# A change to a kernel

A Trainium2 kernel in raw Bass. Each change is traced through the code before it is run; then its result is given, and at the end why.

## The inputs

From the reference program:

~~~python
D_MODEL = 1024
BATCH = 1
SEQ = 256
DEPTH = 1
GRID_W = 64
CTX_LEN = 256
RMS_EPS = 1e-6
SHORT_CONV = 3
D_HYENA = 512
HYENA_ORDER = 2
HYENA_EMB_BANDS = 16
HYENA_EMB_DIM = 1 + 2 * HYENA_EMB_BANDS
HYENA_FILTER_HIDDEN = 64
HYENA_DECAY_TARGET = 1e-2
HYENA_MIN_DECAY = math.log(HYENA_DECAY_TARGET) / 1.5
HYENA_MAX_DECAY = math.log(HYENA_DECAY_TARGET) / 0.3
MLSTM_HEADS = 4
MLSTM_HEAD_DIM = 128
D_MLSTM = MLSTM_HEADS * MLSTM_HEAD_DIM
MLSTM_CHUNK = 128
N_BRANCHES = 2
HY_COLS = (HYENA_ORDER + 1) * D_HYENA
ML_COLS = 4 * D_MLSTM
GATE_COLS = 4 * MLSTM_HEADS
MERGE_COLS = N_BRANCHES * D_MODEL
ML_START = HY_COLS
GATE_START = ML_START + ML_COLS
MERGE_START = GATE_START + GATE_COLS
D_IN_PROJ = MERGE_START + MERGE_COLS
N_EXPERTS = 16
EC_CAPACITY_FACTOR = 2
D_FF_EXPERT = 2 * D_MODEL
DEPTH_2 = 2
N_HEADS = 8
N_KV_HEADS = 2
HEAD_DIM = 64
GQA_GROUP = N_HEADS // N_KV_HEADS
ATTN_WIDTH = N_HEADS * HEAD_DIM
KV_WIDTH = N_KV_HEADS * HEAD_DIM
WINDOW = 128
def setup_inputs(seed=0):
    out = dict(first_inputs(seed))
    for name, value in second_inputs(seed + 1).items():
        if name != "x":
            out[name + "_2"] = value
    return out
def setup_inputs(seed=0):
    import zlib
    import numpy as np
    out = dict(_drawn_inputs(seed))
    spreads = {}
    factors = {'b_ada': 2.824,
     'norm_mix_g': 7.892,
     'norm_ffn_g': 39.789,
     'hy_f_b1': 8.0,
     'hy_f_b2': 6.321,
     'ml_norm_g': 200.0,
     'b_gate_2': 8.0,
     'attn_sink_2': 27.794,
     'ctx': 8.0,
     'c_ctx': 8.0,
     'b_in': 4.137,
     'ml_conv': 8.0}
    for name, (base, spread) in spreads.items():
        noise = np.random.default_rng([zlib.crc32(name.encode()), seed]).standard_normal(out[name].shape)
        drawn = base * np.exp(spread * noise) if base else spread * noise
        out[name] = __import__('jax').numpy.asarray(drawn.astype(out[name].dtype))
    for name, factor in factors.items():
        out[name] = (out[name] * factor).astype(out[name].dtype)
    return out
~~~

## The kernel

This version passes the check below. Parts that the changes do not touch are left out, as marked.

~~~python
from contextlib import ExitStack
import numpy as np
import concourse.bass as bass
from concourse import mybir
from concourse.alu_op_type import AluOpType as ALU
F32 = mybir.dt.float32
F32R = mybir.dt.float32r
U32 = mybir.dt.uint32
ACT = mybir.ActivationFunctionType
X = mybir.AxisListType.X
P = 128
D = 1024
KD = D // P
T = 256
TT = T // P
ROW = 64
HYC = 512
# ... lines 18 to 20 left out
H = 4
VW = P + 2
NE = 16
# ... lines 24 to 31 left out
RING = 8
SLOT = 2048
FIRST_SLOTS = 56
EXPERT_SLOTS = 24
LAYER_SLOTS = 88
N_SLOTS = FIRST_SLOTS + NE * EXPERT_SLOTS + LAYERS * LAYER_SLOTS
def offsets(*widths):
    at, out = 0, {}
    for name, n in widths:
        out[name] = at
        at += n
    return out, at
SPLITS = 3
FFN_SLOTS = [("up", 0), ("up", 1)]
for _i in range(1, FT // 2):
# ... lines 47 to 52 stand in the diff
                       ("f_b1", 1), ("f_b2", 1), ("b_gate", 4), ("not_first", 2), ("eps", 1), ("one", 1),
                       ("token", 2))
LCOLS, N_LCOLS = offsets(("norm", 24), ("b_gates", 16), ("pool_scale", 4), ("sink", 8), ("pool_w", 512))
# ... lines 56 to 58 left out
class Link:
    def __init__(self, eng, sem, trip=None, per_trip=0):
        self.eng, self.sem, self.trip, self.per_trip, self.n = eng, sem, trip, per_trip, 0
    def __call__(self, ins):
        self.n += 1
        ins.then_inc(self.sem, 1)
        self.eng.wait_ge(self.sem, self.n if self.trip is None else self.trip * self.per_trip + self.n)
    def close(self):
        assert self.trip is None or self.n == self.per_trip, self.n
class Region:
    def __init__(self, tensor, at, end):
        self.tensor, self.at, self.end = tensor, at, end
    def take(self, *dims):
        n = int(np.prod(dims))
        v = self.tensor[:, self.at:self.at + n]
        self.at += n
        assert self.at <= self.end, (self.at, self.end)
        if len(dims) == 2:
            return v.rearrange("p (a b) -> p a b", a=dims[0])
        if len(dims) == 3:
            return v.rearrange("p (a b c) -> p a b c", a=dims[0], b=dims[1])
        if len(dims) == 4:
            return v.rearrange("p (a b c d) -> p a b c d", a=dims[0], b=dims[1], c=dims[2])
        return v
def build(nc, d):
    with ExitStack() as ctx:
        def sb(name, shape, dt=F32):
            return ctx.enter_context(nc.sbuf_tensor(name, shape, dt))
        signals = {}
        def sig(name):
# ... lines 89 to 94 stand in the diff
        const = sb("const", [P, 2 * P + T])
# ... lines 96 to 101 stand in the diff
        mod1 = sb("mod1", [P, 2, KD])
        mod2 = sb("mod2", [P, KD])
        stat = sb("stat", [P, 3, 4])
        silu_c = sb("silu_c", [P, KD, 32])
        wgate = sb("wgate", [P, KD, 16])
        vbias = sb("vbias", [P, HYC])
        wrouter = sb("wrouter", [P, KD, NE])
        topi = sb("topi", [P, NE * 2], U32)
        fin_rows = sb("fin_rows", [P, D])
        WIDE = 21590
        with nc.sbuf_tensor("wide", [P, WIDE], F32) as wide:
            pass
        tabs2 = sb("tabs2", [P, N_TABS2])
        LATER = WIDE - N_TABS2
# ... lines 116 to 126 stand in the diff
        def col(name, i=0, n=1, rows=P):
            return cols[0:rows, COLS[name] + i:COLS[name] + i + n]
        def lcol(name, i=0, n=1):
            return lcols[:, LCOLS[name] + i:LCOLS[name] + i + n]
# ... lines 131 to 133 left out
        hT = area_h[:, :].rearrange("p (k t) -> p k t", k=KD)
# ... lines 135 to 159 left out
        turns = r.take(T)
# ... lines 161 to 201 left out
        scat = r.take(T)
# ... lines 203 to 227 stand in the diff
        poolm = tabs2[:, TABS2["pool"]:].rearrange("p (g s t) -> p g s t", g=4, s=TT)
        pool_w = lcols[:, LCOLS["pool_w"]:].rearrange("p (g e) -> p g e", g=4)
        block = ctx.enter_context(nc.Block())
        @block.sync
        def _(sp):
            sp.wait_ge(sig("filt_loaded"), 16)
            for s in range(RING):
                sp.dma_start(ring[:, s, :], d["stream"][s]).then_inc(sig(f"slot_loaded{s}"), 16)
            with sp.Fori(1, N_SLOTS // RING) as rev:
                for s in range(RING):
                    sp.wait_ge(sig("slot_used"), rev * RING + (s + 1 - RING))
                    sp.dma_start(ring[:, s, :], d["stream"][rev * RING + s]).then_inc(sig(f"slot_loaded{s}"), 16)
# ... lines 240 to 244 left out
        def _(act):
# ... lines 246 to 281 left out
            act.dma_start(vbias[:, :], d["vbias"]).then_inc(sig("vbias_loaded"), 16)
# ... lines 283 to 285 left out
            for k in range(0, KD, 2):
                act.wait_ge(sig("hT_ps"), k + 1)
                for s in range(2):
                    last = A.activation(hT[:, k, s * T:(s + 1) * T], ps[:, k, s * T:(s + 1) * T], ACT.Identity,
                                        scale=mod1[:, s, k:k + 1], bias=ada_cols[:, s, k:k + 1])
# ... lines 291 to 316 left out
            A.activation(lnb[0:H, :, :], lnb[0:H, :, :], ACT.Exp, scale=-1.0).then_inc(sig("gate_exps"), 1)
# ... lines 318 to 339 left out
            for h in range(H):
                act.wait_ge(sig("gaps_ready"), h + 1)
                A.activation(ee, ee, ACT.Exp, scale=-1.0).then_inc(sig("decay_ready"), 1)
# ... lines 343 to 350 left out
            for o in range(ORDERS):
# ... lines 352 to 354 left out
                A.copy(z_tok, ps[:, 4:6, :]).then_inc(sig("z_kept"), 1)
                if o == 0:
                    act.wait_ge(sig("hsum_ready"), 1)
                    A.activation(hstat, hstat, ACT.Sqrt, scale=1.0 / P, bias=col("eps")).then_inc(sig("hrms_ready"), 1)
# ... lines 359 to 362 left out
            A.copy(grow, ps[:, 4:6, :].rearrange("p b n -> p (b n)")).then_inc(sig("grow_ready"), 1)
# ... lines 364 to 366 left out
            for k in (0, 1, 4, 5):
                if k % 2 == 0:
                    act.wait_ge(sig("h2T_ps"), k // 2 + 1)
                A.activation(h2T[:, k, :], bank(k // 2)[:, (k % 2) * T:(k % 2 + 1) * T], ACT.Identity,
                             scale=mod2[:, k:k + 1], bias=ada_cols[:, 0, 24 + k:25 + k]).then_inc(sig("h2T_ready"), 1)
# ... lines 372 to 374 left out
            A.copy(grow2, ps[:, 0:2, :].rearrange("p b n -> p (b n)")).then_inc(sig("grow_ready"), 1)
            with act.Fori(0, NE) as e:
# ... lines 377 to 379 left out
                A.copy(ye, ps[:, 6:8, :].rearrange("p b n -> p (b n)")).then_inc(sig("ye_ready"), 1)
            root_mean_square(step, x_tok, sq, 0, sig("rms_ready"), sig("x2_ready"))
            before = step.n
            with act.Fori(0, LAYERS) as l:
                step = Link(act, sig("act_layer_step"), l, 6)
                act.wait_ge(sig("h_ready"), l * 3 * TT + 1)
# ... lines 386 to 424 stand in the diff
                            if i >= 2:
# ... lines 426 to 452 stand in the diff
                A.copy(q2T[:, 0:2, :], bank(0).rearrange("p (j t) -> p j t", j=2))
                A.copy(q2T[:, 2:4, :], bank(1).rearrange("p (j t) -> p j t", j=2))
                A.copy(k2T, bank(2)[:, 0:T]).then_inc(sig("qkT_kept"), 1)
                def exponentials(t):
                    act.wait_ge(sig("max_ready"), l * TT + t + 1)
                    for h in range(8):
                        A.activation(att[:, t, h, :], att[:, t, h, :], ACT.Exp, bias=mst[:, t, 2, h:h + 1],
# ... lines 460 to 474 left out
                A.copy(pooledT, ps[:, 2:4, :].rearrange("p b (j t) -> p (b j) t", j=2)).then_inc(sig("pooled_kept"), 1)
                gate(6)
# ... lines 477 to 490 stand in the diff
            step = Link(act, sig("act_step"))
            step.n = before
            root_mean_square(step, x_tok, sq, 0, sig("rms_ready"), sig("h_ready"), LAYERS * 3 * TT)
        @block.vector
        def _(dve):
            V = nc.vector
            step = Link(dve, sig("dve_step"))
# ... lines 498 to 538 left out
            def ada_row(r, b):
                dve.wait_ge(sig("ada_ps"), r + 1)
                V.tensor_tensor(ada_rows[:, r, :], bank(b), ada_rows[:, r, :], ALU.add).then_inc(sig("ada_row"), 1)
# ... lines 542 to 564 left out
            V.tensor_tensor(gates[0:H], gates[0:H], cols[0:H, COLS["b_gate"]:COLS["b_gate"] + 4].unsqueeze(2)
                            .broadcast_to([H, 4, 2 * T]), ALU.add).then_inc(sig("gates_biased"), 1)
            def short_conv(c, dst, taps, parts):
                dve.wait_ge(sig("unit_kept"), 1 + c + 1 if c < 8 else 1 + c + 4 + 1)
                width = sum(n * w for _, n, w in parts)
# ... lines 570 to 615 left out
            for t in range(2 * TT):
                dve.wait_ge(sig("v_ps"), t + 1)
                V.tensor_tensor(v_tok[:, t, :, 0:P], bank(4 + t).rearrange("p (h e) -> p h e", h=H),
                                vbias[:, :].rearrange("p (h e) -> p h e", h=H), ALU.add).then_inc(sig("v_kept"), 1)
# ... lines 620 to 673 left out
            V.tensor_reduce(hstat, hsq, X, ALU.add).then_inc(sig("hsum_ready"), 1)
# ... lines 675 to 704 left out
            for k in range(KD):
# ... lines 706 to 708 left out
                V.tensor_tensor(merge[:, k, 0, :], merge[:, k, 0, :], merge[:, k, 1, :],
                                ALU.add).then_inc(sig("merged"), 1)
# ... lines 711 to 713 left out
            for t in range(TT):
                dve.wait_ge(sig("mixed1_ps"), t + 1)
                step(V.tensor_tensor(gtmp[:, t, :], two_banks(4 + 2 * t), grow, ALU.mult))
                V.tensor_tensor(x_tok[:, t, :], x_tok[:, t, :], gtmp[:, t, :], ALU.add).then_inc(sig("x1_ready"), 1)
# ... lines 718 to 722 left out
            for k in (2, 3, 6, 7):
                if k % 2 == 0:
                    dve.wait_ge(sig("h2T_ps"), k // 2 + 1)
                V.tensor_scalar(h2T[:, k, :], bank(k // 2)[:, (k % 2) * T:(k % 2 + 1) * T], mod2[:, k:k + 1],
                                ada_cols[:, 0, 24 + k:25 + k], ALU.mult, ALU.add).then_inc(sig("h2T_ready_v"), 1)
# ... lines 728 to 730 left out
            V.tensor_tensor(aff, lg, esum.unsqueeze(2).broadcast_to([P, TT, NE]),
                            ALU.subtract).then_inc(sig("logits_ready"), 1)
# ... lines 733 to 748 left out
            V.tensor_copy(rep[0:NE, 1], topv[0:NE, :].unsqueeze(1).broadcast_to([NE, 4, CAP])).then_inc(sig("top_ready"), 1)
# ... lines 750 to 754 left out
            with dve.Fori(0, NE) as e:
# ... lines 756 to 760 left out
                V.tensor_tensor(xe, xe, ada_cols[:, 0, 24:32].unsqueeze(2).broadcast_to([P, KD, CAP]),
                                ALU.add).then_inc(sig("xe_ready"), 1)
# ... lines 763 to 772 left out
            for t in range(TT):
                step2(V.tensor_tensor(gtmp2[:, t, :], two_banks(2 * t), grow2, ALU.mult))
                V.tensor_tensor(x_tok[:, t, :], x_tok[:, t, :], gtmp2[:, t, :], ALU.add).then_inc(sig("x2_ready"), 1)
# ... lines 776 to 779 left out
                    V.scalar_tensor_tensor(x_tok[:, t, :], x_tok[:, t, :], stat[:, 0, t:t + 1], fin_rows[:, :],
                                           ALU.mult, ALU.mult).then_inc(done, 1)
# ... lines 782 to 818 stand in the diff
                            if i >= 4:
                                dve.wait_ge(sig("down_step"), (l * 2 + f) * DOWN_STEPS + (i - 4) // 2 + 1)
                            b = bank(4 + i % 4)[:, T:]
                            V.tensor_tensor(hid_hi[:, i % 4, :], b, sa2[:, i % 2, :], ALU.mult)
                            V.tensor_tensor(hid[:, i % 2, :], b, sa2[:, i % 2, :], ALU.mult).then_inc(sig("hid_mid"), 1)
# ... lines 824 to 837 stand in the diff
                def table(f):
                    return rope[:, f].unsqueeze(2).broadcast_to([P, TT, 10, 8])
                tmp = [rtmp[:, i].rearrange("p t (h c) -> p t h c", c=8) for i in range(4)]
# ... lines 841 to 845 left out
                V.tensor_tensor(q2, tmp[2], tmp[3], ALU.add).then_inc(sig("rope_ready"), 1)
                def scores(t):
# ... lines 848 to 850 left out
                    V.scalar_tensor_tensor(a, ps[:, 0:4, :].rearrange("p b (f k) -> p (b f) k", f=2), 0.125,
                                           amask[:, t, :].unsqueeze(1).broadcast_to([P, 8, T]),
                                           ALU.mult, ALU.add).then_inc(sig("scores_kept"), 1)
# ... lines 854 to 858 left out
                def probabilities(t):
                    dve.wait_ge(sig("att_exp"), l * TT + t + 1)
                    a = att[:, t, :, :]
                    m = mst[:, t, 0, :]
                    step(V.tensor_tensor(m, mst[:, t, 3, :], mst[:, t, 1, :], ALU.add))
                    step(V.reciprocal(m, m))
                    V.tensor_tensor(a, a, m.unsqueeze(2).broadcast_to([P, 8, T]),
                                    ALU.mult).then_inc(sig("att_ready"), 1)
                def keep_att(c):
# ... lines 868 to 889 stand in the diff
                                    ALU.add).then_inc(sig("h_ready"), 1)
# ... lines 891 to 895 left out
        def _(pe):
            M = nc.tensor
            pending = [0]
            def mm(out, lhsT, rhs, start=True, stop=True, ready=None, free=0, **more):
                ins = M.matmul(out, lhsT, rhs, start=start, stop=stop, **more)
                pending[0] += free
                if ready is not None:
                    ins.then_inc(ready, 1)
                elif pending[0]:
                    ins.then_inc(sig("slot_used"), pending[0])
                    pending[0] = 0
            def turn(out, src, rows=P, ready=None):
# ... lines 908 to 910 left out
                elif pending[0]:
                    ins.then_inc(sig("slot_used"), pending[0])
                    pending[0] = 0
            def slot(n, turns=0):
                pe.wait_ge(sig(f"slot_loaded{n % RING}"), (turns + n // RING) * 16 + 16)
                return ring[:, n % RING, :]
# ... lines 917 to 980 left out
            def features(units, at, width):
                for i, n in enumerate(units):
                    w = slot(at + i // 2)
                    b = unit_bank(n)
                    for k in range(KD):
                        a = (i % 2) * 1024 + k * P
                        mm(b[:, 0:width], w[:, a:a + P], hT[:, k, 0:width], start=k == 0, stop=k == KD - 1,
                           free=int(k == KD - 1 and i % 2 == 1), ready=sig("unit_ready") if k == KD - 1 else None)
            features(range(1, 5), 8, 2 * T)
            features(range(5, 9), 10, T)
            for t in range(2 * TT):
                for k in range(KD):
                    w = slot(12 + k // 4)
                    a = (k % 4) * 512
                    mm(bank(4 + t), hT[:, k, t * P:(t + 1) * P], w[:, a:a + 512], start=k == 0, stop=k == KD - 1,
                       free=int(t == 3 and k % 4 == 3), ready=sig("v_ps") if k == KD - 1 else None)
# ... lines 997 to 1000 left out
            for n, (rows, off) in enumerate(((g_in, 0), (lnb, 0), (lnb, T), (g_in, T))):
                for s in range(2):
                    for t in range(TT):
                        a = off + t * P
                        at = (n * 4 + s * 2 + t) * H
# ... lines 1006 to 1059 left out
            def merge_units(*units):
                for n in units:
# ... lines 1062 to 1064 left out
                    for k in range(KD):
                        a = ((n - 33) % 2) * 1024 + k * P
                        last = k == KD - 1
                        mm(bank(6 + n % 2)[:, 0:T], w[:, a:a + P], hT[:, k, 0:T], start=k == 0, stop=last,
                           free=int(last and n % 2 == 0), ready=sig("unit_ready") if last else None)
# ... lines 1070 to 1110 left out
            def branches(at, turns, bank_of, kept, ya, yb, ready):
                for k in range(KD):
                    w = slot(at + k // 2, turns)
                    kept(k)
                    b = bank_of(k)
                    for g, y in enumerate((ya, yb)):
                        for i in range(4):
                            a = (k % 2) * 1024 + g * 512 + i * P
                            last = g == 1 and i == 3
                            mm(b[:, g * T:(g + 1) * T], w[:, a:a + P], y(i), start=i == 0, stop=i == 3,
                               free=int(last and k % 2 == 1), ready=ready if last else None)
# ... lines 1122 to 1126 left out
            def token_out(at, turns, banks, x, tiles, ready):
                for i in range(tiles // 2):
                    w = slot(at + i, turns)
                    for t in range(TT):
                        for j in range(2):
                            k = 2 * i + j
                            src = x(k)
                            for c in range(2):
                                last = j == c == 1
                                mm(bank(banks + 2 * t + c), src[:, t * P:(t + 1) * P],
                                   w[:, j * 1024 + c * 512:j * 1024 + (c + 1) * 512], start=k == 0,
                                   stop=k == tiles - 1, free=int(last and t == 1),
                                   ready=ready if last and i == tiles // 2 - 1 else None)
# ... lines 1140 to 1175 left out
            with pe.Fori(0, NE) as e:
                turns = e * (EXPERT_SLOTS // RING) + turns0
# ... lines 1178 to 1195 left out
                for i in range(8):
                    w = slot(2 * KD + i, turns)
                    for c in range(2):
                        for j in range(2):
# ... lines 1200 to 1202 left out
                            mm(bank(6 + c)[32 * q:32 * q + 32, :], hTe[:, q, 32 * g:32 * g + 32],
                               w[:, j * 1024 + c * 512:j * 1024 + (c + 1) * 512], start=g == 0, stop=g == 3,
                               free=int(last), ready=sig("ye_ps") if last and i == 7 else None)
# ... lines 1206 to 1215 left out
            turns1 = (FIRST_SLOTS + NE * EXPERT_SLOTS) // RING
            with pe.Fori(0, LAYERS) as l:
                turns = l * (LAYER_SLOTS // RING) + turns1
                def norm(n):
                    for t in range(TT):
                        pe.wait_ge(sig("norm2_ready"), (l * 3 + n) * TT + t + 1)
# ... lines 1222 to 1237 stand in the diff
                    mm(out, lhs[1], rhs[0], start=False, stop=stop, **more)
# ... lines 1239 to 1246 stand in the diff
                            b = bank(4 + i % 4)
# ... lines 1248 to 1254 stand in the diff
                                             (u_hi[:, k, :], u_lo[:, k, :]), k == 0, k == KD - 1,
                                             free=int(last), ready=sig("ffn_ps") if last else None)
                        else:
                            pe.wait_ge(sig("hid_done"), l * 2 * FT + f * FT + 2 * i + 2)
                            for t in range(TT):
                                for j in range(2):
                                    k = 2 * i + j
                                    for c in range(2):
# ... lines 1263 to 1265 left out
                                        product3(bank(2 * t + c), h, [v[:, a:a + 512] for v in w], k == 0,
                                                 k == FT - 1, free=int(last and t == 1),
# ... lines 1268 to 1296 stand in the diff
                pe.wait_ge(sig("vp_kept"), l + 1)
                for j in range(5):
                    for t in range(TT):
                        turn(bank(j // 2)[:, (j % 2) * T + t * P:(j % 2) * T + (t + 1) * P],
# ... lines 1301 to 1343 left out
                for j in range(4):
                    for f in range(2):
                        for k in range(TT):
                            mm(bank(j // 2)[64 * f:64 * f + 64, (j % 2) * T:(j % 2 + 1) * T],
# ... lines 1348 to 1362 stand in the diff
                pe.sem_inc(sig("slot_used"), pending[0] + 1)
                pending[0] = 0
# ... lines 1365 to 1405 left out
def lay_out(a):
# ... lines 1407 to 1422 left out
    ML = 3 * HYC
# ... lines 1424 to 1483 left out
    out["vbias"] = np.tile(b_in[ML + 1024:ML + 1536][None, :], (P, 1))
# ... lines 1485 to 1499 left out
~~~

## The check

Each version is built for the chip and then run in the instruction-level simulator with its race detector on. The run must end, and the outputs must be finite and agree with the reference within bounds. A version can fail by a data race, a semaphore race, a deadlock, NaN or inf, wrong values, a read of memory that it has not written, or a refusal by the build. The simulator fills memory that was never written with NaN and refuses most reads of bytes that still belong to an earlier tile.

## Change 1, to the kernel above

~~~diff
--- before.py
+++ after.py
@@ -47,6 +47,8 @@
     FFN_SLOTS += [("up", 2 * _i), ("up", 2 * _i + 1), ("down", _i - 1)]
 FFN_SLOTS.append(("down", FT // 2 - 1))
 FFN_AT = (0, 54)
+MIX_AT = 33
+SPLIT_SLOTS = 87
 DOWN_STEPS = FT // 2 + 1
 COLS, N_COLS = offsets(("c", 16), ("g_mix", 8), ("g_ffn", 8), ("b_hy", 12), ("b_q", 4), ("b_k", 4), ("b_o", 4),
                        ("b_merge", 16), ("hy_conv", 36), ("ml_conv", 24), ("skip", 8), ("ml_g", 4),
@@ -89,6 +91,8 @@
             if name not in signals:
                 signals[name] = ctx.enter_context(nc.semaphore(name))
             return signals[name]
+        with nc.sbuf_tensor("ring_lo", [P, RING, SLOT], F32R) as ring_lo:
+            pass
         ring = sb("ring", [P, RING, SLOT])
         cols = sb("cols", [P, N_COLS])
         lcols = sb("lcols", [P, N_LCOLS])
@@ -96,6 +100,8 @@
         ident, ones, iota = const[:, 0:P], const[:, P:2 * P], const[:, 2 * P:]
         x_tok = sb("x_tok", [P, TT, D])
         area_n = sb("area_n", [P, 4096])
+        with nc.sbuf_tensor("area_hr", [P, 4096], F32R) as area_hr:
+            pass
         area_h = sb("area_h", [P, 4096])
         ada_rows = sb("ada_rows", [P, 3, 512])
         ada_cols = sb("ada_cols", [P, 2, 48])
@@ -116,11 +122,14 @@
         with nc.sbuf_tensor("later", [P, LATER], F32) as later:
             pass
         w_hi = sb("w_hi", [P, SPLITS, SLOT], F32R)
-        w_lo = sb("w_lo", [P, SPLITS, SLOT], F32R)
         u_hi = sb("u_hi", [P, KD, T], F32R)
         u_lo = sb("u_lo", [P, KD, T], F32R)
+        HELD = SPLITS * SLOT + 2 * KD * T
+        with nc.sbuf_tensor("hid_area", [P, 8 * T], F32) as hid_area:
+            pass
         hid_hi = sb("hid_hi", [P, 4, T], F32R)
         hid_lo = sb("hid_lo", [P, 4, T], F32R)
+        mixer_area = sb("mixer_area", [P, LATER - HELD - 8 * T])
         ps = ctx.enter_context(nc.psum_tensor("ps", [P, 8, 512], F32))
         def bank(i):
             return ps[:, i, :]
@@ -203,25 +212,25 @@
         grow2 = r.take(D)
         gtmp2 = r.take(TT, D)
         sq = area_n[:, 2048:3072]
-        uT = area_h[:, 0:2048].rearrange("p (k t) -> p k t", k=KD)
-        mT = area_h[:, 2048:].rearrange("p (k t) -> p k t", k=KD)
         r = Region(area_n, 3072, 4096)
         sa2 = r.take(2, T)
         hid = r.take(2, T)
-        r = Region(later, 0, LATER)
+        r = Region(hid_area, 0, 8 * T)
         qk = r.take(TT, 10, 64)
+        rtmp = r.take(4, TT, 80)
+        pooledT = hid_area[:, 0:4 * T].rearrange("p (g t) -> p g t", g=4)
+        r = Region(mixer_area, 0, LATER - HELD - 8 * T)
+        sgate = r.take(KD, 2, T)
         p_tok = r.take(TT, 512)
-        v2 = r.take(TT, P)
         q2T = r.take(4, T)
         k2T = r.take(T)
-        r.at = 2 * SLOT
-        a2T = r.take(4, T)
-        mixT = r.take(4, T)
-        att = r.take(TT, 8, T)
-        sgate = r.take(KD, 2, T)
-        rtmp = r.take(4, TT, 80)
-        pooledT = r.take(4, T)
         mst = r.take(TT, 4, 8)
+        v2 = vbias[:, 0:TT * P].rearrange("p (t e) -> p t e", t=TT)
+        att = area_h[:, :].rearrange("p (t h k) -> p t h k", t=TT, h=8)
+        r = Region(area_hr, 0, 4096)
+        mixT = r.take(2, 4, T)
+        a2T = r.take(2, 4, T)
+        mT = (u_hi, u_lo)
         attT = area_n[:, :].rearrange("p (k h q) -> p k h q", k=TT, h=8)
         rope = tabs2[:, 0:32].rearrange("p (f t c) -> p f t c", f=2, t=TT)
         amask = tabs2[:, TABS2["amask"]:TABS2["pool"]].rearrange("p (t k) -> p t k", t=TT)
@@ -386,39 +395,29 @@
                 act.dma_start(lcols[:, :], d["lcols"][l]).then_inc(sig("lcols_loaded"), 16)
                 def norm(n):
                     root_mean_square(step, x_tok, sq, 0, sig("rms2_ready"), sig("h_ready"), (l * 3 + n) * TT)
-                def norm_turned(n):
-                    for b in (1, 3):
+                first = FIRST_SLOTS + NE * EXPERT_SLOTS
+                def upper(n):
+                    turn = l * (LAYER_SLOTS // RING) + (first + n) // RING
+                    act.wait_ge(sig(f"slot_loaded{n % RING}"), turn * 16 + 16)
+                    if n >= SPLITS:
+                        act.wait_ge(sig("slot_used"), l * LAYER_SLOTS + first + n + 1 - SPLITS)
+                    A.copy(w_hi[:, n % SPLITS, :], ring[:, n % RING, :]).then_inc(sig("w_hi_ready"), 1)
+                def upper_turned(n):
+                    for b in range(4):
                         act.wait_ge(sig("uT_ps"), l * 12 + n * 4 + b + 1)
                         for k in (2 * b, 2 * b + 1):
-                            last = A.activation(uT[:, k, :], bank(b)[:, (k % 2) * T:(k % 2 + 1) * T], ACT.Copy,
+                            last = A.activation(u_hi[:, k, :], bank(b)[:, (k % 2) * T:(k % 2 + 1) * T], ACT.Copy,
                                                 scale=lcol("norm", 8 * n + k))
-                        last.then_inc(sig("uT_ready_a"), 1)
+                        last.then_inc(sig("u_hi_ready"), 1)
                 def ffn(f):
-                    first = FIRST_SLOTS + NE * EXPERT_SLOTS + FFN_AT[f]
-                    def upper(n):
-                        if n >= len(FFN_SLOTS):
-                            return
-                        turn = l * (LAYER_SLOTS // RING) + (first + n) // RING
-                        act.wait_ge(sig(f"slot_loaded{(first + n) % RING}"), turn * 16 + 16)
-                        if n >= SPLITS:
-                            act.wait_ge(sig("slot_used"), l * LAYER_SLOTS + first + n + 1 - SPLITS)
-                        A.copy(w_hi[:, n % SPLITS, :], ring[:, (first + n) % RING, :]).then_inc(sig("w_hi_ready"), 1)
-                    if f == 1:
-                        for n in range(2):
-                            upper(n)
                     norm(2 * f)
                     if f == 0:
                         upper(0)
                         act.wait_ge(sig("lcols_loaded"), l * 16 + 16)
-                    for b in range(4):
-                        act.wait_ge(sig("uT_ps"), l * 12 + f * 8 + b + 1)
-                        for k in (2 * b, 2 * b + 1):
-                            last = A.activation(u_hi[:, k, :], bank(b)[:, (k % 2) * T:(k % 2 + 1) * T], ACT.Copy,
-                                                scale=lcol("norm", 16 * f + k))
-                        last.then_inc(sig("u_hi_ready"), 1)
+                    upper_turned(2 * f)
                     if f == 0:
                         upper(1)
-                    upper(2)
+                    upper(FFN_AT[f] + 2)
                     for n, (kind, i) in enumerate(FFN_SLOTS):
                         if kind == "up":
                             act.wait_ge(sig("ffn_ps"), l * 2 * FT + f * FT + i + 1)
@@ -426,27 +425,32 @@
                                 act.wait_ge(sig("hid_done"), l * 2 * FT + f * FT + i - 1)
                             A.activation(sa2[:, i % 2, :], bank(4 + i % 4)[:, 0:T],
                                          ACT.Silu).then_inc(sig("silu2_ready"), 1)
-                        upper(n + SPLITS)
+                        if n + SPLITS < len(FFN_SLOTS) + (2 if f == 0 else 0):
+                            upper(FFN_AT[f] + n + SPLITS)
                 ffn(0)
                 norm(1)
-                norm_turned(1)
+                upper_turned(1)
+                for n in range(MIX_AT + 2, MIX_AT + 7):
+                    upper(n)
                 act.wait_ge(sig("qkvp_ps"), l + 1)
                 for t in range(TT):
                     A.copy(qk[:, t, 0:8, :].rearrange("p (j f) c -> p j f c", f=2),
-                           bank(t).rearrange("p (f j c) -> p j f c", f=2, j=4))
+                           bank(4 + t).rearrange("p (f j c) -> p j f c", f=2, j=4))
                     last = A.copy(qk[:, t, 8:10, :],
                                   bank(2)[:, t * T:t * T + P].rearrange("p (f c) -> p f c", f=2))
                 last.then_inc(sig("qk_kept"), 1)
                 for t in range(TT):
                     A.copy(v2[:, t, :], bank(2)[:, t * T + P:(t + 1) * T])
-                    last = A.copy(p_tok[:, t, :], bank(3 + t))
+                    last = A.copy(p_tok[:, t, :], bank(3 * (1 - t)))
                 last.then_inc(sig("vp_kept"), 1)
+                upper(MIX_AT + 7)
                 def gate(k):
                     act.wait_ge(sig("gate_ps"), l * KD + k + 1)
                     for g in range(2):
                         last = A.activation(sgate[:, k, g, :], bank(6 + k % 2)[:, g * T:(g + 1) * T], ACT.Sigmoid,
                                             bias=lcol("b_gates", 8 * g + k))
                     last.then_inc(sig("gate_kept"), 1)
+                    upper(MIX_AT + 8 + k)
                 for k in range(2):
                     gate(k)
                 act.wait_ge(sig("qkT_ps"), l + 1)
@@ -477,14 +481,16 @@
                 for g in range(4):
                     if g == 0:
                         act.wait_ge(sig("mixed_ps"), l + 1)
-                    last = A.activation(mixT[:, g, :], bank(2 + g // 2)[:, (g % 2) * T:(g % 2 + 1) * T], ACT.Copy,
+                    last = A.activation(mixT[:, 0, g, :], bank(2 + g // 2)[:, (g % 2) * T:(g % 2 + 1) * T], ACT.Copy,
                                         scale=lcol("pool_scale", g))
-                last.then_inc(sig("mixT_ready"), 1)
+                last.then_inc(sig("mixT_hi"), 1)
                 gate(7)
                 keep_att(5)
                 keep_att(7)
                 act.wait_ge(sig("a2T_ps"), l + 1)
-                A.copy(a2T, ps[:, 0:2, :].rearrange("p b (j t) -> p (b j) t", j=2)).then_inc(sig("a2T_kept"), 1)
+                A.copy(a2T[:, 0], ps[:, 0:2, :].rearrange("p b (j t) -> p (b j) t", j=2)).then_inc(sig("a2T_hi"), 1)
+                for n in range(MIX_AT + 16, FFN_AT[1] + 2):
+                    upper(n)
                 ffn(1)
                 step.close()
             act.dma_start(fin_rows[:, :], d["fin_rows"][1]).then_inc(sig("fin_loaded"), 16)
@@ -782,37 +788,30 @@
             dve.wait_ge(sig("fin_loaded"), 16)
             final_norm(3 * TT, sig("h_ready"))
             with dve.Fori(0, LAYERS) as l:
-                step = Link(dve, sig("dve_layer_step"), l, 3 * TT + 1 + TT * 4 + KD)
+                step = Link(dve, sig("dve_layer_step"), l, 3 * TT + 1 + TT * 4 + 2 * KD)
                 def norm(n):
                     normalize(step, sig("rms2_ready"), (l * 3 + n) * TT, 0, x_tok, xn, sig("norm2_ready"))
-                def norm_turned(n):
-                    for b in (0, 2):
-                        dve.wait_ge(sig("uT_ps"), l * 12 + n * 4 + b + 1)
+                def lower(n):
+                    dve.wait_ge(sig("w_hi_ready"), l * SPLIT_SLOTS + n + 1)
+                    V.tensor_tensor(ring_lo[:, n % RING, :], ring[:, n % RING, :], w_hi[:, n % SPLITS, :].bitcast(F32),
+                                    ALU.subtract).then_inc(sig("w_ready"), 1)
+                def lower_turned(n):
+                    for b in range(4):
+                        dve.wait_ge(sig("u_hi_ready"), l * 12 + n * 4 + b + 1)
                         for k in (2 * b, 2 * b + 1):
-                            last = V.tensor_scalar(uT[:, k, :], bank(b)[:, (k % 2) * T:(k % 2 + 1) * T],
-                                                   lcol("norm", 8 * n + k), None, ALU.mult)
-                        last.then_inc(sig("uT_ready"), 1)
-                def lower(f, n):
-                    if n < len(FFN_SLOTS):
-                        at = (FIRST_SLOTS + NE * EXPERT_SLOTS + FFN_AT[f] + n) % RING
-                        dve.wait_ge(sig("w_hi_ready"), (l * 2 + f) * len(FFN_SLOTS) + n + 1)
-                        V.tensor_tensor(w_lo[:, n % SPLITS, :], ring[:, at, :], w_hi[:, n % SPLITS, :].bitcast(F32),
-                                        ALU.subtract).then_inc(sig("w_ready"), 1)
+                            last = V.scalar_tensor_tensor(u_lo[:, k, :], bank(b)[:, (k % 2) * T:(k % 2 + 1) * T],
+                                                          lcol("norm", 8 * n + k), u_hi[:, k, :].bitcast(F32),
+                                                          ALU.mult, ALU.subtract)
+                        last.then_inc(sig("u_ready"), 1)
                 def ffn(f):
                     norm(2 * f)
                     if f == 0:
-                        lower(f, 0)
+                        lower(0)
                         dve.wait_ge(sig("lcols_loaded"), l * 16 + 16)
-                    for b in range(4):
-                        dve.wait_ge(sig("u_hi_ready"), l * 8 + f * 4 + b + 1)
-                        for k in (2 * b, 2 * b + 1):
-                            last = V.scalar_tensor_tensor(u_lo[:, k, :], bank(b)[:, (k % 2) * T:(k % 2 + 1) * T],
-                                                          lcol("norm", 16 * f + k), u_hi[:, k, :].bitcast(F32),
-                                                          ALU.mult, ALU.subtract)
-                        last.then_inc(sig("u_ready"), 1)
+                    lower_turned(2 * f)
                     if f == 0:
-                        lower(f, 1)
-                    lower(f, 2)
+                        lower(1)
+                    lower(FFN_AT[f] + 2)
                     for n, (kind, i) in enumerate(FFN_SLOTS):
                         if kind == "up":
                             dve.wait_ge(sig("silu2_ready"), l * 2 * FT + f * FT + i + 1)
@@ -824,14 +823,17 @@
                             dve.wait_ge(sig("hid_mid"), l * 2 * FT + f * FT + i + 1)
                             V.tensor_tensor(hid_lo[:, i % 4, :], hid[:, i % 2, :], hid_hi[:, i % 4, :].bitcast(F32),
                                             ALU.subtract).then_inc(sig("hid_done"), 1)
-                        lower(f, n + SPLITS)
+                        if n + SPLITS < len(FFN_SLOTS) + (2 if f == 0 else 0):
+                            lower(FFN_AT[f] + n + SPLITS)
                     for t in range(TT):
                         dve.wait_ge(sig("down_step"), (l * 2 + f + 1) * DOWN_STEPS - 1 + t)
                         V.scalar_tensor_tensor(x_tok[:, t, :], two_banks(2 * t), 0.5, x_tok[:, t, :],
                                                ALU.mult, ALU.add).then_inc(sig("h_ready"), 1)
                 ffn(0)
                 norm(1)
-                norm_turned(1)
+                lower_turned(1)
+                for n in range(MIX_AT + 2, MIX_AT + 7):
+                    lower(n)
                 dve.wait_ge(sig("qk_kept"), l + 1)
                 dve.wait_ge(sig("tabs2_loaded"), 16)
                 q1, q2 = qk[:, :, :, 0:8], qk[:, :, :, 8:16]
@@ -868,22 +870,44 @@
                     dve.wait_ge(sig("attT_ps"), l * 8 + c + 1)
                     V.tensor_copy(attT[:, (c // 2) % 2, 0:4, (c // 4) * P:(c // 4 + 1) * P],
                                   bank(4).rearrange("p (h q) -> p h q", h=4)).then_inc(sig("attT_kept"), 1)
+                for n in range(MIX_AT + 7, MIX_AT + 10):
+                    lower(n)
                 scores(0)
+                lower(MIX_AT + 10)
                 probabilities(0)
+                lower(MIX_AT + 11)
                 scores(1)
+                lower(MIX_AT + 12)
                 keep_att(0)
                 keep_att(2)
+                lower(MIX_AT + 13)
                 probabilities(1)
+                lower(MIX_AT + 14)
+                for g in range(4):
+                    if g == 0:
+                        dve.wait_ge(sig("mixT_hi"), l + 1)
+                    last = V.scalar_tensor_tensor(mixT[:, 1, g, :], bank(2 + g // 2)[:, (g % 2) * T:(g % 2 + 1) * T],
+                                                  lcol("pool_scale", g), mixT[:, 0, g, :].bitcast(F32),
+                                                  ALU.mult, ALU.subtract)
+                last.then_inc(sig("mixT_ready"), 1)
                 keep_att(4)
                 keep_att(6)
+                lower(MIX_AT + 15)
+                dve.wait_ge(sig("a2T_hi"), l + 1)
+                V.tensor_tensor(a2T[:, 1], ps[:, 0:2, :].rearrange("p b (j t) -> p (b j) t", j=2),
+                                a2T[:, 0].bitcast(F32), ALU.subtract).then_inc(sig("a2T_ready"), 1)
                 for k in range(KD):
                     dve.wait_ge(sig("branch2_ps"), l * KD + k + 1)
                     g = sgate[:, k, :, :].rearrange("p g t -> p (g t)")
                     step(V.tensor_tensor(g, bank(6 + k % 2), g, ALU.mult))
-                    V.tensor_tensor(mT[:, k, :], sgate[:, k, 0, :], sgate[:, k, 1, :],
-                                    ALU.add).then_inc(sig("mT_ready"), 1)
-                    if k in (5, 7):
-                        lower(1, (k - 5) // 2)
+                    V.tensor_tensor(mT[0][:, k, :], sgate[:, k, 0, :], sgate[:, k, 1, :], ALU.add)
+                    step(V.tensor_tensor(sgate[:, k, 0, :], sgate[:, k, 0, :], sgate[:, k, 1, :], ALU.add))
+                    V.tensor_tensor(mT[1][:, k, :], sgate[:, k, 0, :], mT[0][:, k, :].bitcast(F32),
+                                    ALU.subtract).then_inc(sig("mT_ready"), 1)
+                    if k % 2 == 1:
+                        lower(MIX_AT + 16 + k // 2)
+                for n in range(MIX_AT + 20, FFN_AT[1] + 2):
+                    lower(n)
                 for t in range(TT):
                     dve.wait_ge(sig("mixer_ps"), l * TT + t + 1)
                     V.tensor_tensor(x_tok[:, t, :], two_banks(2 * t), x_tok[:, t, :],
@@ -1222,16 +1246,17 @@
                         for k in range(KD):
                             turn(bank(k // 2)[:, (k % 2) * T + t * P:(k % 2) * T + (t + 1) * P],
                                  xn[:, t, k * P:(k + 1) * P], ready=sig("uT_ps") if k % 2 == 1 and t == 1 else None)
-                    if n == 1:
-                        pe.wait_ge(sig("uT_ready"), l * 2 + 2)
-                        pe.wait_ge(sig("uT_ready_a"), l * 2 + 2)
-                def pair(at, w, b, ready):
+                def split(n):
+                    pe.wait_ge(sig("w_ready"), l * SPLIT_SLOTS + n + 1)
+                    return w_hi[:, n % SPLITS, :], ring_lo[:, n % RING, :]
+                def pair(w, b, ready):
                     for g in range(2):
                         for k in range(KD):
                             a = g * 1024 + k * P
                             last = g == 1 and k == KD - 1
-                            mm(b[:, g * T:(g + 1) * T], w[:, a:a + P], uT[:, k, :], start=k == 0, stop=k == KD - 1,
-                               free=int(last), ready=ready if last else None)
+                            product3(b[:, g * T:(g + 1) * T], [v[:, a:a + P] for v in w],
+                                     (u_hi[:, k, :], u_lo[:, k, :]), k == 0, k == KD - 1,
+                                     free=int(last), ready=ready if last else None)
                 def product3(out, lhs, rhs, start, stop, **more):
                     mm(out, lhs[0], rhs[0], start=start, stop=False)
                     mm(out, lhs[0], rhs[1], start=False, stop=False)
@@ -1239,8 +1264,7 @@
                 def ffn(f, at):
                     norm(2 * f)
                     for n, (kind, i) in enumerate(FFN_SLOTS):
-                        pe.wait_ge(sig("w_ready"), l * 2 * len(FFN_SLOTS) + f * len(FFN_SLOTS) + n + 1)
-                        w = (w_hi[:, n % SPLITS, :], w_lo[:, n % SPLITS, :])
+                        w = split(at + n)
                         if kind == "up":
                             if i >= 4:
                                 pe.wait_ge(sig("hid_done"), l * 2 * FT + f * FT + i - 3)
@@ -1248,7 +1272,7 @@
                             for g in range(2):
                                 for k in range(KD):
                                     if n == g == 0 and k % 2 == 0:
-                                        pe.wait_ge(sig("u_ready"), l * 8 + f * 4 + k // 2 + 1)
+                                        pe.wait_ge(sig("u_ready"), l * 12 + f * 8 + k // 2 + 1)
                                     a = g * 1024 + k * P
                                     last = g == 1 and k == KD - 1
                                     product3(b[:, g * T:(g + 1) * T], [v[:, a:a + P] for v in w],
@@ -1268,29 +1292,31 @@
                                                  ready=sig("down_step") if last and (t == 1 or k == FT - 1)
                                                  else None)
                 ffn(0, 0)
-                at = 33
                 norm(1)
+                def token_in(n, ks, out, ready=None):
+                    w = split(MIX_AT + n)
+                    for i, k in enumerate(ks):
+                        if n < 2 and k % 2 == 0:
+                            pe.wait_ge(sig("u_ready"), l * 12 + 4 + k // 2 + 1)
+                        for t in range(TT):
+                            last = t == 1 and k == ks[-1]
+                            product3(out(t), [v[:, k, t * P:(t + 1) * P] for v in (u_hi, u_lo)],
+                                     [v[:, i * 512:(i + 1) * 512] for v in w], k == 0, k == KD - 1,
+                                     free=int(last), ready=ready if last else None)
+                token_in(0, range(0, 4), lambda t: bank(4 + t))
+                token_in(1, range(4, 8), lambda t: bank(4 + t))
+                w = split(MIX_AT + 2)
                 for t in range(TT):
                     for k in range(KD):
-                        w = slot(at + k // 4, turns)
-                        a = (k % 4) * 512
-                        mm(bank(t), uT[:, k, t * P:(t + 1) * P], w[:, a:a + 512], start=k == 0, stop=k == KD - 1,
-                           free=int(t == 1 and k % 4 == 3))
-                w = slot(at + 2, turns)
-                for t in range(TT):
-                    for k in range(KD):
-                        mm(bank(2)[:, t * T:(t + 1) * T], uT[:, k, t * P:(t + 1) * P], w[:, k * T:(k + 1) * T],
-                           start=k == 0, stop=k == KD - 1, free=int(t == 1 and k == KD - 1))
-                for t in range(TT):
-                    for k in range(KD):
-                        w = slot(at + 3 + k // 4, turns)
-                        a = (k % 4) * 512
-                        mm(bank(3 + t), uT[:, k, t * P:(t + 1) * P], w[:, a:a + 512], start=k == 0, stop=k == KD - 1,
-                           free=int(t == 1 and k % 4 == 3), ready=sig("qkvp_ps") if t == 1 and k == KD - 1 else None)
+                        product3(bank(2)[:, t * T:(t + 1) * T], [v[:, k, t * P:(t + 1) * P] for v in (u_hi, u_lo)],
+                                 [v[:, k * T:(k + 1) * T] for v in w], k == 0, k == KD - 1,
+                                 free=int(t == 1 and k == KD - 1))
+                token_in(3, range(0, 4), lambda t: bank(3 * (1 - t)))
+                token_in(4, range(4, 8), lambda t: bank(3 * (1 - t)), sig("qkvp_ps"))
                 def gate(k):
                     if k >= 2:
                         pe.wait_ge(sig("gate_kept"), l * KD + k - 1)
-                    pair(at + 5 + k, slot(at + 5 + k, turns), bank(6 + k % 2), sig("gate_ps"))
+                    pair(split(MIX_AT + 5 + k), bank(6 + k % 2), sig("gate_ps"))
                 for k in range(2):
                     gate(k)
                 pe.wait_ge(sig("rope_ready"), l + 1)
@@ -1348,15 +1374,33 @@
                                v2[:, k, 64 * f:64 * f + 64], attT[:, k, 4 * f + j, :], start=k == 0, stop=k == 1,
                                ready=sig("a2T_ps") if j == 3 and f == k == 1 else None)
                 pe.wait_ge(sig("mixT_ready"), l + 1)
-                pe.wait_ge(sig("a2T_kept"), l + 1)
                 pe.wait_ge(sig("gate_kept"), l * KD + KD)
-                def kept2(k):
+                for k in range(KD):
+                    w = split(MIX_AT + 13 + k // 2)
                     if k >= 2:
                         pe.wait_ge(sig("mT_ready"), l * KD + k - 1)
-                branches(at + 13, turns, lambda k: bank(6 + k % 2), kept2, lambda i: a2T[:, i, :],
-                         lambda i: mixT[:, i, :], sig("branch2_ps"))
-                pe.wait_ge(sig("mT_ready"), l * KD + KD)
-                token_out(at + 17, turns, 0, lambda k: mT[:, k, :], KD, sig("mixer_ps"))
+                    for g, y in ((1, mixT), (0, a2T)):
+                        if k == g == 0:
+                            pe.wait_ge(sig("a2T_ready"), l + 1)
+                        for i in range(4):
+                            a = (k % 2) * 1024 + g * 512 + i * P
+                            last = g == 0 and i == 3
+                            product3(bank(6 + k % 2)[:, g * T:(g + 1) * T], [v[:, a:a + P] for v in w],
+                                     (y[:, 0, i, :], y[:, 1, i, :]), i == 0, i == 3,
+                                     free=int(last and k % 2 == 1), ready=sig("branch2_ps") if last else None)
+                for i in range(KD // 2):
+                    w = split(MIX_AT + 17 + i)
+                    pe.wait_ge(sig("mT_ready"), l * KD + 2 * i + 2)
+                    for t in range(TT):
+                        for j in range(2):
+                            k = 2 * i + j
+                            for c in range(2):
+                                a = j * 1024 + c * 512
+                                last = j == c == 1
+                                product3(bank(2 * t + c), [v[:, k, t * P:(t + 1) * P] for v in mT],
+                                         [v[:, a:a + 512] for v in w], k == 0, k == KD - 1,
+                                         free=int(last and t == 1),
+                                         ready=sig("mixer_ps") if last and i == KD // 2 - 1 else None)
                 ffn(1, 54)
                 slot(LAYER_SLOTS - 1, turns)
                 pe.wait_ge(sig("down_step"), (l + 1) * 2 * DOWN_STEPS)
~~~

### Trace

1. Hunks in order. Constants `MIX_AT = 33`, `SPLIT_SLOTS = 87`. `ring_lo` (F32R) is opened and closed before `ring`; `area_hr` likewise before `area_h`. `w_lo` goes; `hid_area` and `mixer_area` come. Views: `v2` to `vbias`, `att` to `area_h`, `mixT`/`a2T` to `area_hr`, `mT` to `(u_hi, u_lo)`. ACT: `upper(n)` over the layer, `upper_turned`, q from banks 4/5, p from banks 3/0, `upper` inside `gate`, `mixT_hi`, `a2T_hi`. DVE: step count `2 * KD`, `lower` into `ring_lo`, `lower_turned`, interleaved lowers, lo parts of mixT, a2T, mT. PE: `split`, `product3` for the mixer's products with split weights, new waits.

2. Layout. Each closed tensor returns its bytes, so `ring_lo` takes the same bytes as `ring` (equal sizes), `area_hr` those of `area_h`, and `hid_area` (8*256 = 2048) those of `hid_hi` + `hid_lo` (1024 + 1024). `mixer_area` is LATER - 10240 - 2048, so the group totals exactly LATER. N_TABS2 is not printed. Rope 32, amask 512 and pool 2048 suggest 2592, giving LATER 18998 and mixer 6710. Takes: sgate 4096, p_tok 1024, q2T 1024, k2T 256, mst 64, in all 6464. It fits under that reading. hid_area: qk 1280 + rtmp 640 = 1920 of 2048. area_hr: 2048 + 2048 = 4096.

3. Slot sequence. FFN has 33 entries, hence FT = 22. ACT uppers: 0, 1, 2, then 3..34 (bound n+3 < 35); 35..39; 40; gates 41..48; `range(49, 56)`; 56; then 57..86 (n+3 < 33). That is 87 calls. DVE: 0..34, 35..39, 40..42, 43, 44, 45, 46, 47, 48, then 49..52 at k = 1, 3, 5, 7, then 53..55, 56, 57..86. The orders agree, and `l * SPLIT_SLOTS + n + 1` holds. first = 440 = 55*8, so `n % RING` names the right ring slot.

4. In-place residual: does anybody need the original ring bytes after `lower(n)`? ACT reads them before `w_hi_ready`, on which DVE waits. PE reads `ring_lo` after `w_ready`. SP refills after `slot_used`, which follows PE. `w_hi[n%3]` is rewritten only after slot n-3 is counted; at n = 0..2 of a new layer, the wait on h_ready in the norm covers slots 84..86.

5. Transposed input. The semaphores `u_hi_ready` and `u_ready` now rise by 12 per layer; PE uses `l*12 + f*8` and `l*12 + 4`. `token_in(0)` needs pieces b = 0, 1 and `token_in(1)` b = 2, 3, writing banks 4 and 5 while banks 0..3 are still being read. Banks 0, 2, 3 are written only after all four `u_ready`. Banks 4/5 were last read for units 20/21, closed by hid_done in ffn(0).

6. Zero regions. Bank 2 halves run one after the other, t = 0 finished before t = 1 starts. `pair` and the branch groups do the same with g. As the Trainium skill's PSUM page puts it, a start clears bits and leaves data, so a finished half survives. token_in keeps t in separate banks.

7. Pending frees: a last matmul with a `ready` semaphore defers its `slot_used` to the next plain matmul. Can this stop `upper`? Slot 32's is released by the turns of norm(1), before upper(35). upper(40) needs slot 37: token_in(4) carries qkvp_ps, released by gate 0's first matmul, needing lower(38), which DVE runs before `qk_kept`. upper(41) needs slot 38, released in gate 1. upper(42) needs slot 39, released by the first q turn; that waits on vp_kept (already given) and rope_ready. DVE does rope before lower(40). Closed.

8. Middle gates. DVE puts lower(43) before probabilities(0), lower(44) before scores(1), lower(45) after it, lower(46) after keep_att(2), lower(47) after probabilities(1). These need gates 2..6 on ACT and their release on PE. ACT 460-474 and PE 1301-1343 are left out, so this interleaving cannot be closed from print. The visible end fits: ACT does gate(6), mixT, gate(7), keep_att(5), keep_att(7). Gate 7 on PE needs lower(45), which comes after scores(1).

9. DVE now waits `mixT_hi` before keep_att(4). If PE turned c = 6 before the mixed matmuls, it would stall for the copy of c = 4. ACT copies c = 5 only after mixT and gate(7), which suggests PE turns t = 1 late. It remains possible but unshown.

10. Overlay of att. mixT covers att[:,0], a2T covers att[:,1]. Chunks c = 0..3 are t = 0. ACT's keep_att(1) and (3) must lie in the hidden lines, since only 5 and 7 follow; keep_att(3) waits for the fourth transpose, so att[:,0] is finished. a2T_hi follows `a2T_ps`, after all transposes. mixT lo reads banks 2/3 after ACT's reads, and PE next writes them in the output product, after mixT_ready.

11. Other reuse. pooledT covers qk, whose transposes precede qkT_ps, well before the pooled copy. v2 replaces vbias, used only in the first part. ACT writes qk over hid after qkvp_ps, behind ffn(0) on PE. `mT` overwrites u_hi/u_lo after `branch2_ps`; gate matmuls came earlier, and the Trainium skill states that matmuls complete in program order.

12. mT on DVE: mT[0] reads sgate; the next instruction overwrites sgate[:,k,0] in place and is waited on by step; then mT[1] reads both. Does that wait cover mT[0]'s write? It is the earlier instruction of a strict FIFO engine, so its completion precedes the waited one. The write-after-read pair is same-order elementwise, but there is no wait between its two instructions. Steps per k are two, matching `2 * KD`.

13. Branch phase. k = 1 on DVE ends in lower(49), which needs slot 46 used: freed at k = 2's first matmul, needing mT_ready 1 and lower(47). Both are given. k = 3: slot 47 by k = 4. k = 5: slot 48 by k = 6. k = 7: lower(52) needs slot 49, freed by the first output matmul, which needs lower(50) and mT_ready 2. lower(53), (54), (55) need slots 50, 51, 52; each needs a lower already made. Slot 53 then gives mixer_ps twice, and norm(2)'s turns free it before upper(56).

14. Operands. The new DVE instructions have at most one PSUM input, write 4-byte SBUF, and start at partition 0. Matmul pairs are F32R on both sides, produced by converting writes. Shapes agree: 4x256 for a2T and mixT, 128x128 by 128x512 in token_in.

15. Weighing: no printed line fails. The riskiest new accesses are the in-place `ring_lo` write, closed by `w_hi_ready`, and mixT over att. What stays open is a stall among the middle gates in unprinted order. The forecast is a pass, with deadlock as the main alternative.

Verdict before the run: it passes the check (chance of passing: 80 in 100).

### Result

The version passed the check. It also gave the right result on a Trainium2 chip.

## Why change 1 passed

A near version failed with a data race:

~~~text
PsumBankConflict: PSUM bank conflict (core 0): PE WRITE(ps) and the earlier DVE READ(ps) both use PSUM bank 1, partitions 0-31, and nothing orders them: the earlier instruction is DVE instruction #542 and engine PE is only synchronized with DVE instructions through #540.
[cut]
~~~

From that version to this one:

~~~diff
--- before.py
+++ after.py
@@ -436,5 +436,5 @@
                 for t in range(TT):
                     A.copy(qk[:, t, 0:8, :].rearrange("p (j f) c -> p j f c", f=2),
-                           bank(t).rearrange("p (f j c) -> p j f c", f=2, j=4))
+                           bank(4 + t).rearrange("p (f j c) -> p j f c", f=2, j=4))
                     last = A.copy(qk[:, t, 8:10, :],
                                   bank(2)[:, t * T:t * T + P].rearrange("p (f c) -> p f c", f=2))
@@ -442,5 +442,5 @@
                 for t in range(TT):
                     A.copy(v2[:, t, :], bank(2)[:, t * T + P:(t + 1) * T])
-                    last = A.copy(p_tok[:, t, :], bank(3 + t))
+                    last = A.copy(p_tok[:, t, :], bank(3 * (1 - t)))
                 last.then_inc(sig("vp_kept"), 1)
                 upper(MIX_AT + 7)
@@ -1294,19 +1294,24 @@
                 ffn(0, 0)
                 norm(1)
-                def token_in(n, ks, width, out, ready=None):
+                def token_in(n, ks, out, ready=None):
                     w = split(MIX_AT + n)
                     for i, k in enumerate(ks):
-                        if n == 0 or (n == 1 and k % 2 == 0):
+                        if n < 2 and k % 2 == 0:
                             pe.wait_ge(sig("u_ready"), l * 12 + 4 + k // 2 + 1)
                         for t in range(TT):
                             last = t == 1 and k == ks[-1]
                             product3(out(t), [v[:, k, t * P:(t + 1) * P] for v in (u_hi, u_lo)],
-                                     [v[:, i * width:(i + 1) * width] for v in w], k == 0, k == KD - 1,
+                                     [v[:, i * 512:(i + 1) * 512] for v in w], k == 0, k == KD - 1,
                                      free=int(last), ready=ready if last else None)
-                token_in(0, range(0, 4), 512, lambda t: bank(t))
-                token_in(1, range(4, 8), 512, lambda t: bank(t))
-                token_in(2, range(0, 8), T, lambda t: bank(2 + 3 * t)[:, 0:T])
-                token_in(3, range(0, 4), 512, lambda t: bank(3 + t))
-                token_in(4, range(4, 8), 512, lambda t: bank(3 + t), sig("qkvp_ps"))
+                token_in(0, range(0, 4), lambda t: bank(4 + t))
+                token_in(1, range(4, 8), lambda t: bank(4 + t))
+                w = split(MIX_AT + 2)
+                for t in range(TT):
+                    for k in range(KD):
+                        product3(bank(2)[:, t * T:(t + 1) * T], [v[:, k, t * P:(t + 1) * P] for v in (u_hi, u_lo)],
+                                 [v[:, k * T:(k + 1) * T] for v in w], k == 0, k == KD - 1,
+                                 free=int(t == 1 and k == KD - 1))
+                token_in(3, range(0, 4), lambda t: bank(3 * (1 - t)))
+                token_in(4, range(4, 8), lambda t: bank(3 * (1 - t)), sig("qkvp_ps"))
                 def gate(k):
                     if k >= 2:
~~~

The easiest break is PE starting the mixer input product while ACT and DVE still read the transposed tiles out of banks 0 to 3. `lower_turned` signals `u_ready` once per bank. `token_in(0, ...)` therefore starts at k = 0 with only piece b = 0 finished.

The near version wrote `bank(t)`. After the first `u_ready`, its t = 1 product went into bank 1, whose DVE read for b = 1 nothing had ordered before it. The message names that pair: PE write and DVE #542 on bank 1, with PE synchronized only through #540. Likely #540 is the last read of bank 0, since each bank gets two `scalar_tensor_tensor` reads.

Here `token_in(0, range(0, 4), lambda t: bank(4 + t))` writes banks 4 and 5. Units 20 and 21 used them last, and the last "down" entry of `ffn(0, 0)` waits for 22 counts of `hid_done`. Banks 2, 3 and 0 are written only after `token_in(1, ...)` has waited at k = 6 for the fourth `u_ready`, which follows every read by both engines. ACT's copies read the same moved banks, `bank(4 + t)` and `bank(3 * (1 - t))`.

The rule comes from the message and the Trainium skill's PSUM page: two engines on one bank and quadrant must be ordered.

The trace in hindsight. The forecast was right. Step 5 decided it: it put the early products in banks 4 and 5, closed them with `hid_done`, and kept banks 0, 2 and 3 behind all four `u_ready`. That is the near version's fault, though step 15 ranked `ring_lo` and the att overlay as riskier.

Recounted and agreeing: 87 split slots, 440 as first slot, mixer takes of 6464.

Step 2 assumed an N_TABS2 of 2592; the clean build shows only that the space sufficed. Steps 8, 9 and 10 rested on left-out lines. The pass settles that the middle gates do not deadlock and that the simulator finds no race in the att overlay; the chip run gave right values.

To carry over. When a PE product is made to start after only part of a multi-bank PSUM read has been signalled, check each output bank of the first product against the banks whose readers have not yet signalled, and check who last read any bank it was moved to.
